# A change to a kernel

A Trainium2 kernel in Tile. Each change is traced through the code before it is run; then its result is given, and at the end why.

## The inputs

From the reference program:

~~~python
D_MODEL = 1024
BATCH = 1
SEQ = 1024
DEPTH = 1
ATT_HEADS = 8
ATT_KV_HEADS = 2
ATT_HEAD_DIM = 64
ATT_GROUP = ATT_HEADS // ATT_KV_HEADS
ATT_Q_DIM = ATT_HEADS * ATT_HEAD_DIM
ATT_KV_DIM = ATT_KV_HEADS * ATT_HEAD_DIM
WINDOW = 128
ATT_BLOCK = 128
ROPE_DIM = ATT_HEAD_DIM // 4
ROPE_THETA = 500000.0
GLA_HEADS = 4
GLA_KEY_DIM = D_MODEL // 2
GLA_VAL_DIM = D_MODEL
GLA_DK = GLA_KEY_DIM // GLA_HEADS
GLA_DV = GLA_VAL_DIM // GLA_HEADS
GLA_GATE_RANK = 16
GLA_GATE_NORM = 16.0
GLA_CHUNK = 64
N_EXPERTS = 16
EXPERT_FF = D_MODEL
CAPACITY_FACTOR = 2
PLE_DIM = 256
EPS = 1e-6
IN_SIZES = (ATT_Q_DIM, ATT_KV_DIM, ATT_KV_DIM,
            GLA_KEY_DIM, GLA_KEY_DIM, GLA_VAL_DIM, GLA_VAL_DIM,
            GLA_GATE_RANK, GLA_GATE_RANK, D_MODEL, D_MODEL)
IN_DIM = ATT_Q_DIM + 2 * ATT_KV_DIM + 2 * GLA_KEY_DIM + 2 * GLA_VAL_DIM + 2 * GLA_GATE_RANK + 2 * D_MODEL
kernel_name = "hybrid_swa_gla_ecmoe_block"
_drawn_inputs = setup_inputs
def setup_inputs(seed: int = 0) -> dict:
    key = jax.random.key(seed)
    ks = jax.random.split(key, 32)
    f32 = jnp.float32
    L, D = DEPTH, D_MODEL
    def w(k, shape, fan_in):
        return jax.random.normal(k, shape, f32) * (fan_in ** -0.5)
    def gain(k, shape):
        return 1.0 + 0.1 * jax.random.normal(k, shape, f32)
    x = jax.random.normal(ks[0], (BATCH, SEQ, D), f32)
    p = jax.random.normal(ks[1], (L, BATCH, SEQ, PLE_DIM), f32)
    offsets = jax.random.randint(ks[2], (BATCH, 1), 0, 1024, dtype=jnp.int32)
    positions = jnp.arange(SEQ, dtype=jnp.int32)[None, :] + offsets
    return {
        "x": x,
        "p": p,
        "positions": positions,
        "norm_mix": gain(ks[3], (L, D)),
        "w_in": w(ks[4], (L, D, IN_DIM), D),
        "gla_gate_up_fwd": w(ks[5], (L, GLA_GATE_RANK, GLA_KEY_DIM), GLA_GATE_RANK),
        "gla_gate_bias_fwd": 1.0 + 0.5 * jax.random.normal(ks[6], (L, GLA_KEY_DIM), f32),
        "gla_gate_up_bwd": w(ks[7], (L, GLA_GATE_RANK, GLA_KEY_DIM), GLA_GATE_RANK),
        "gla_gate_bias_bwd": 1.0 + 0.5 * jax.random.normal(ks[8], (L, GLA_KEY_DIM), f32),
        "attn_sink": 0.5 * jax.random.normal(ks[9], (L, ATT_HEADS), f32),
        "gla_norm": gain(ks[10], (L, GLA_VAL_DIM)),
        "w_branch_attn": w(ks[11], (L, ATT_Q_DIM, D), ATT_Q_DIM),
        "w_branch_gla": w(ks[12], (L, GLA_VAL_DIM, D), GLA_VAL_DIM),
        "w_out": w(ks[13], (L, D, D), D),
        "norm_ffn": gain(ks[14], (L, D)),
        "w_router": w(ks[15], (L, D, N_EXPERTS), D),
        "w_exp_gate": w(ks[16], (L, N_EXPERTS, D, EXPERT_FF), D),
        "w_exp_up": w(ks[17], (L, N_EXPERTS, D, EXPERT_FF), D),
        "w_exp_down": w(ks[18], (L, N_EXPERTS, EXPERT_FF, D), EXPERT_FF),
        "norm_ple": gain(ks[19], (L, D)),
        "w_ple_gate": w(ks[20], (L, D, D), D),
        "w_ple": w(ks[21], (L, PLE_DIM, D), PLE_DIM),
        "norm_final": gain(ks[22], (D,)),
    }
def setup_inputs(seed=0):
    import zlib
    import numpy as np
    out = dict(_drawn_inputs(seed))
    spreads = {}
    factors = {'attn_sink': 8.0, 'norm_ple': 3.221}
    for name, (base, spread) in spreads.items():
        noise = np.random.default_rng([zlib.crc32(name.encode()), seed]).standard_normal(out[name].shape)
        drawn = base * np.exp(spread * noise) if base else spread * noise
        out[name] = __import__('jax').numpy.asarray(drawn.astype(out[name].dtype))
    for name, factor in factors.items():
        out[name] = (out[name] * factor).astype(out[name].dtype)
    return out
~~~

## The kernel

This version passes the check below. Parts that the changes do not touch are left out, as marked.

~~~python
import math
from contextlib import ExitStack, contextmanager
from functools import partial
import concourse.bass as bass
import concourse.tile as tile
from concourse import mybir
from concourse._compat import with_exitstack
F32 = mybir.dt.float32
F32R = mybir.dt.float32r
BF16 = mybir.dt.bfloat16
I32 = mybir.dt.int32
U8 = mybir.dt.uint8
# ... lines 13 to 16 left out
X = mybir.AxisListType.X
T = 1024
NT = 8
D = 1024
KC = 8
# ... lines 22 to 26 left out
SIZE = {F32: 4, F32R: 4, I32: 4, BF16: 2, U8: 1}
class Lines:
    def __init__(self, pool, behind=0):
        self.pool, self.behind = pool, behind
    def tile(self, shape, dt, behind=0, **kw):
        n = math.prod(shape[1:])
        if self.behind:
            at = behind // SIZE[dt]
            t = self.pool.tile([shape[0], n + self.behind // SIZE[dt]], dt, **kw)[:, at:at + n]
            return self.shaped(t, shape)
        per = 128 // SIZE[dt]
        if n % per == 0:
            return self.pool.tile(shape, dt, **kw)
        return self.shaped(self.pool.tile([shape[0], -(-n // per) * per], dt, **kw)[:, 0:n], shape)
# ... lines 41 to 46 left out
def lines(pool, behind=0):
    with pool as p:
        yield Lines(p, behind)
# ... lines 50 to 56 left out
):
# ... lines 58 to 64 left out
    def pool(name, bufs=1, side=None, space=None, behind=0):
        kw = {}
        if side:
            kw["side"] = side
        if space is not None:
            kw["space"] = space
        if space != DRAM:
            kw["reuse_waits"] = "tile"
        made = tc.tile_pool(name=name, bufs=bufs, **kw)
        return made if space is not None or name == "small" else lines(made, behind)
    ctx.enter_context(tc.tile_pool(name="edge", bufs=1, side="right")).tile([128, 24], F32, name="edge")
    const = ctx.enter_context(pool("const"))
    small = ctx.enter_context(pool("small", bufs=3))
    ctx.enter_context(tc.tile_pool(name="edge_small", bufs=1)).tile([128, EDGE_SMALL], F32, name="edge_small")
# ... lines 79 to 81 left out
    BUFS = {"mm": 2, "tr": 2, "a": 2, "b": 2}
    def bank(tag="mm"):
        return ps.tile([128, 512], F32, tag=tag, name="ps_" + tag, bufs=BUFS[tag])
    def bcast_row(ap1d, n):
        return bass.AP(tensor=ap1d.tensor, offset=ap1d.offset, ap=[[0, 128], [1, n]])
    in_order, behind = [False], [None]
    def on_pe(ins):
        if in_order[0]:
            if behind[0] is not None:
                tc.add_manual_dep(ins.ins, behind[0].name,
                                  mybir.DependencyInfo(mybir.DependencyClass.NoSync, mybir.DependencyReason.DATA),
                                  reason="program order")
            behind[0] = ins.ins
        return ins
    def matmul(*args, **kw):
        return on_pe(nc.tensor.matmul(*args, **kw))
    def turn(*args):
        return on_pe(nc.tensor.transpose(*args))
    def split(hi, lo, src, eng=nc.vector):
        return nc.scalar.copy(hi, src), eng.tensor_sub(lo, src, hi)
# ... lines 102 to 105 left out
    def rstd_of(ssum, n, n_col=1, sp=None, eng=nc.vector):
        sp = sp or small
        shape = [128, n_col]
        v = sp.tile(shape, F32, name=f"rs_v{n_col}")
        eng.tensor_scalar(v, ssum, 1.0 / n, EPS, op0=ALU.mult, op1=ALU.add)
# ... lines 111 to 113 left out
        eng.tensor_scalar(y.bitcast(I32), t.bitcast(I32), -1.0, float(0x5F3759DF), op0=ALU.mult, op1=ALU.add)
        for c in (-3.0, -12.0, None):
# ... lines 116 to 120 left out
            if c is not None:
                eng.scalar_tensor_tensor(y, t, c, y, op0=ALU.add, op1=ALU.mult)
            else:
                eng.tensor_scalar(t, t, -0.5 / 4096, 1.5 / 16, op0=ALU.mult, op1=ALU.add)
                eng.tensor_mul(y, y, t)
        return y
    ident = const.tile([128, 128], F32, name="ident")
    nc.gpsimd.memset(ident, 1.0)
    nc.gpsimd.affine_select(ident, ident, pattern=[[1, 128]], compare_op=ALU.is_equal,
# ... lines 130 to 135 left out
    aT_h = aT_pool.tile([128, KC, T], F32R, name="aT_h")
    aT_l = aT_pool.tile([128, KC, T], F32R, name="aT_l")
    sinkb = const.tile([128, 8], F32, name="sinkb")
    cols = const.tile([128, 40], F32, name="cols")
    gnorm, nfcol, plcol, posc = cols[:, 0:8], cols[:, 16:24], cols[:, 24:32], cols[:, 32:40]
# ... lines 141 to 143 left out
    def small_constants(tmpc, after, behind):
# ... lines 145 to 149 left out
        nc.scalar.dma_start(sinkb, bcast_row(sink, 8))
# ... lines 151 to 153 left out
        pt = bank("a")
        turn(pt[:, 0:32], gst, ident[0:32, 0:32])
        turn(pt[:, 32:40], posf, ident[0:8, 0:8])
        nc.vector.tensor_copy(cols, pt[:, 0:40])
# ... lines 158 to 160 left out
        with tc.issue_after(behind):
            nc.vector.tensor_copy(identb, ident)
            nc.vector.tensor_scalar(bmask, jp, 0.0, None, op0=ALU.is_lt)
            nc.vector.tensor_scalar(tri, jp, 0.0, None, op0=ALU.is_ge)
            nc.vector.tensor_scalar(nsink, sinkb, -1.0, None, op0=ALU.mult)
    cosT = const.tile([128, 8, 8], F32, name="cosT")
    sinT = const.tile([128, 8, 8], F32, name="sinT")
    iot = const.tile([128, 128], BF16, name="iot")
    nc.gpsimd.iota(iot, pattern=[[1, 128]], base=1, channel_multiplier=0, allow_small_or_imprecise_dtypes=True)
    tok = const.tile([128, NT, 2], BF16, name="tok")
    nc.gpsimd.iota(tok[:, :, 0], pattern=[[128, NT]], base=0, channel_multiplier=0, allow_small_or_imprecise_dtypes=True)
    nc.gpsimd.iota(tok[:, :, 1], pattern=[[0, NT]], base=0, channel_multiplier=1, allow_small_or_imprecise_dtypes=True)
    posT = const.tile([128, NT, NE], BF16, name="posT")
    TOK = 192
    whl = ctx.enter_context(pool("whl", bufs=4, behind=256))
    def piece(loads, kc=KC, n=256, hl=None, cuts=1, eng=nc.vector, behind=0):
        raw = wraw.tile([128, kc, n], F32, tag="raw", name="raw")
        h, l = [(hl or whl).tile([128, kc, n], F32R, tag=x if hl else "hi", name=x, behind=behind)
                for x in ("wh", "wl")]
        for i in range(cuts):
            ks = slice(i * kc // cuts, (i + 1) * kc // cuts)
            for c0, ap in loads:
                nc.sync.dma_start(raw[:, ks, c0:c0 + ap.shape[1]], ap.rearrange("(c p) n -> p c n", p=128)[:, ks])
        for i in range(cuts):
            ks = slice(i * kc // cuts, (i + 1) * kc // cuts)
            split(h[:, ks], l[:, ks], raw[:, ks], eng[i] if type(eng) is tuple else eng)
        return h, l
    def proj_tok(ps_ap, w, t, c0, n):
        tt = slice(t * 128, (t + 1) * 128)
# ... lines 190 to 201 stand in the diff
    sg_d = dram.tile([2, D, T], F32, name="sg_d")
    m1_d = dram.tile([D, T], F32, name="m1_d")
    oT_d = dram.tile([D, T], F32, name="oT_d")
    b_d = dram.tile([4, 4, 128, 512], F32, name="b_d")
# ... lines 206 to 219 stand in the diff
                    nc.gpsimd.dma_start(sg_d[g, r0:r0 + 128, half * 512:half * 512 + 512], s1)
            if type(sg) is not list:
                nc.gpsimd.dma_start(sg_d[g, r0:r0 + 128].rearrange("p (h t) -> p h t", h=2), sg)
    sB = ExitStack()
    qtp = sB.enter_context(pool("qtp", bufs=NT))
    atA = sB.enter_context(pool("atA", bufs=2))
    gp = sB.enter_context(pool("gp"))
    new_sg = lambda: gp.tile([128, 2, 512], F32, tag="sgr", name="sgr", bufs=2)
    kT_h = atA.tile([128, 2, T], F32R, name="kT_h", bufs=1)
    kT_l = atA.tile([128, T], F32R, name="kT_l", bufs=1)
    va = atA.tile([128, NT, 128], F32, name="va", bufs=1)
    identb = atA.tile([128, 128], BF16, name="identb", bufs=1)
    amask = atA.tile([128, 2, 128], BF16, name="amask", bufs=1)
    nc.gpsimd.memset(amask, 0.0)
    nc.gpsimd.affine_select(amask[:, 0], amask[:, 0], pattern=[[1, 128]], compare_op=ALU.is_ge,
                            fill=-1e30, base=0, channel_multiplier=-1)
    nc.gpsimd.affine_select(amask[:, 1], amask[:, 1], pattern=[[-1, 128]], compare_op=ALU.is_ge,
                            fill=-1e30, base=0, channel_multiplier=1)
    nsink = atA.tile([128, 8], F32, name="nsink", bufs=1)
    def rope(dst, t, nh, pre):
        v = dst.rearrange("p (h d) -> p h d", d=64)
        t1, t2 = v[:, :, 0:8], v[:, :, 8:16]
        cs = cosT[:, t].unsqueeze(1).to_broadcast([128, nh, 8])
        sn = sinT[:, t].unsqueeze(1).to_broadcast([128, nh, 8])
        tm = [atA.tile([128, nh, 8], F32, name=f"{pre}{i}", bufs=1) for i in range(4)]
        nc.vector.tensor_tensor(tm[0], t1, cs, op=ALU.mult)
        nc.vector.tensor_tensor(tm[1], t2, sn, op=ALU.mult)
        nc.vector.tensor_tensor(tm[2], t2, cs, op=ALU.mult)
# ... lines 248 to 250 left out
    def kv_tile(t):
        pq = bank("mm")
        proj_tok(pq[:, 0:256], w_kv, t, 0, 256)
        nc.vector.tensor_copy(va[:, t], pq[:, 128:256])
        kt = atA.tile([128, 128], F32, name="kt", bufs=1)
        nc.scalar.copy(kt, pq[:, 0:128])
        rope(kt, t, 2, "rk")
        return kt
    def k_turned(t, kt):
        pt = bank("a")
        tt = slice(t * 128, (t + 1) * 128)
        turn(pt[:, 0:128], kt, ident)
        for g in range(2):
            r, o = [slice(i * 64, i * 64 + 64) for i in (g, 1 - g)]
            nc.scalar.copy(kT_h[r, g, tt], pt[r, 0:128])
            nc.gpsimd.tensor_copy(kT_h[o, g, tt], kT_h[r, g, tt])
            nc.vector.tensor_sub(kT_l[r, tt], pt[r, 0:128], kT_h[r, g, tt])
    qts, qT, w_q = [], {}, []
    def q_proj(t):
        qt = qtp.tile([128, 512], F32, name="qt")
        pq = bank("b")
        for g in range(2):
            proj_tok(pq[:, g * 256:(g + 1) * 256], w_q[g], t, 0, 256)
        nc.scalar.copy(qt.rearrange("p (c g d) -> p g c d", g=2, d=64),
                       pq.rearrange("p (g c d) -> p g c d", g=2, d=64))
        rope(qt, t, 8, "rq")
        qts.append(qt)
    with pool("wqp", behind=256) as wqp, pool("pro", bufs=2) as pro, pool("pro1") as pro1:
# ... lines 279 to 281 left out
        def load_x(t):
            xt = pro.tile([128, D], F32, name="xt", bufs=4)
            nc.sync.dma_start(xt, x[t * 128:(t + 1) * 128])
            xts.append(xt)
        load_x(0)
        nc.sync.dma_start(nmix, bcast_row(norm_mix, D))
        w_kv = piece([(0, w_in[:, C_KA:C_KA + 256])], cuts=2, eng=(nc.vector, nc.gpsimd), behind=TOK)
        load_x(1)
        w_q.append(piece([(0, w_in[:, 0:256])], cuts=2, behind=TOK))
        load_x(2)
        w_q.append(piece([(0, w_in[:, 256:512])], hl=wqp, cuts=2, behind=64))
        load_x(3)
        rs = {}
        def norm_tile(t):
            if t + 4 < NT:
                load_x(t + 4)
            if t in (0, 1, 2, 4, 6):
                grp = range(t, t + (2 if t > 1 else 1))
                for u in grp:
                    junk = pro.tile([128, D], F32, name="a")
                    nc.scalar.activation(junk, xts[u], AF.Square, accum_out=ss[:, u:u + 1])
# ... lines 303 to 308 left out
            else:
                for cs, eng in ((slice(0, 512), nc.vector), (slice(512, D), nc.gpsimd)):
                    eng.tensor_mul(a[:, cs], xts[t][:, cs], nmix[:, cs])
                diag = pro1.tile([128, 128], F32, name="diag")
                made = nc.vector.tensor_scalar(diag, ident, rs[t], None, op0=ALU.mult)
            for g in range(2):
                pt = bank("tr")
                for c in range(4):
                    o, i = slice(c * 128, (c + 1) * 128), slice((g * 4 + c) * 128, (g * 4 + c + 1) * 128)
                    if t:
                        turn(pt[:, o], a[:, i], ident)
# ... lines 320 to 322 left out
                turned = split(aT_h[sl], aT_l[sl], pt.rearrange("p (c t) -> p c t", c=4))[1]
# ... lines 324 to 327 left out
        def rotary():
# ... lines 329 to 336 left out
            nc.vector.tensor_scalar(nrd, ang, 1.0 / (2 * math.pi), MAGIC, op0=ALU.mult, op1=ALU.add)
            nc.vector.tensor_scalar(nrd, nrd, -MAGIC, None, op0=ALU.add)
            for c in (C1, C2, C3):
                nc.vector.scalar_tensor_tensor(ang, nrd, -c, ang, op0=ALU.mult, op1=ALU.add)
            nc.vector.tensor_scalar(ang, ang, 3.1415925, -3.1415925, op0=ALU.min, op1=ALU.max)
            nc.scalar.activation(sinT, ang, AF.Sin)
            nc.scalar.activation(cosT, ang, AF.Sin, scale=0.5)
            nc.vector.tensor_mul(cosT, cosT, cosT)
            nc.vector.tensor_scalar(cosT, cosT, -2.0, 1.0, op0=ALU.mult, op1=ALU.add)
# ... lines 346 to 360 left out
    def z_proj():
        with pool("zw") as zw:
            wz = zw.tile([128, KC, 32], F32, name="wz")
            nc.scalar.dma_start(wz, w_in[:, C_Z:C_Z + 32].rearrange("(c p) n -> p c n", p=128))
            wzp = zw.tile([128, KC, 64], F32R, name="wzp")
            split(wzp[:, :, 0:32], wzp[:, :, 32:64], wz)
            nc.gpsimd.memset(zT[96:128].bitcast(F32), 1.0)
            for half in range(2):
                hs = slice(half * 512, half * 512 + 512)
                pz = bank()
                for k in range(KC):
                    if k:
                        matmul(pz[0:32], wzp[:, k, 0:32], aT_l[:, k, hs], start=False, stop=False)
                    matmul(pz[0:64], wzp[:, k], aT_h[:, k, hs], start=k == 0, stop=k == KC - 1)
                    if k == 0:
                        matmul(pz[0:32], wzp[:, k, 0:32], aT_l[:, k, hs], start=False, stop=False)
                z2 = zw.tile([32, 512], F32, name="z2", bufs=2)
                nc.scalar.copy(z2, pz[32:64])
                z = zw.tile([32, 512], F32, name="z", bufs=2)
                nc.vector.tensor_add(z, z2, pz[0:32])
                nc.scalar.copy(zT[0:32, hs], z)
                nc.gpsimd.tensor_copy(zT[32:64, hs], zT[0:32, hs])
                nc.vector.tensor_sub(zT[64:96, hs], z, zT[0:32, hs])
            U0 = zw.tile([128, 2, 512], F32, name="U0")
            nc.gpsimd.memset(U0, 0.0)
            for d, (up, bias) in enumerate(((up_f, bias_f), (up_b, bias_b))):
                for b in range(3):
                    nc.scalar.dma_start(U0[b * 32 + d * 16:b * 32 + d * 16 + 16, d], up)
                for b in range(2):
                    nc.scalar.dma_start(U0[96 + b:97 + b, d], bias.unsqueeze(0))
            nc.scalar.copy(U, U0)
# ... lines 392 to 398 left out
            nc.vector.tensor_scalar(him, lowm, -1.0, 1.0, op0=ALU.mult, op1=ALU.add)
            nc.vector.tensor_copy(U[32:64], ul[32:64])
            nc.vector.tensor_scalar(ul[96:128], ul[96:128], lowm[96:128], None, op0=ALU.mult)
            nc.vector.scalar_tensor_tensor(U[96:128], U[96:128].bitcast(F32), him[96:128], ul[96:128],
                                           op0=ALU.mult, op1=ALU.add)
    gate_proj(0, 0, new_sg)
    z_proj()
    with pool("lp") as lp:
        one = lp.tile([128, 128], F32, name="one")
        nc.gpsimd.memset(one, 1.0)
        for h in range(4):
            if h:
                gate_proj(0, h, new_sg)
            lt = lp.tile([128, 4, 512], F32, name="lt", bufs=2)
            lm = lp.tile([128, 4, 512], F32, name="lm", bufs=2)
            for u in (3, 2, 1, 0):
                pp = bank("a")
# ... lines 416 to 420 left out
            nc.scalar.activation(lt, lt, AF.Exp, scale=-1.0)
            nc.scalar.activation(lt, lt, AF.Ln, bias=1.0)
            mid = small.tile([128, 4, 2, 2], F32, name="mid")
            for u in (3, 2, 1, 0):
                nc.vector.tensor_sub(lt[:, u], lm[:, u], lt[:, u])
                for c in range(4):
                    ls = slice(c * 128, c * 128 + 128)
                    a, b = lm[:, u, ls], lt[:, u, ls]
                    if c >= 2:
                        a, b = a[:, ::-1], b[:, ::-1]
                    nc.vector.tensor_tensor_scan(a, one, b, 0.0, op0=ALU.mult, op1=ALU.add)
                bc = lm[:, u].rearrange("p (c l) -> p c l", l=128)
                md = mid[:, u].rearrange("p d c -> p (d c)")
                nc.vector.tensor_copy(md, bc[:, :, 63])
                nc.gpsimd.tensor_tensor(bc, bc, md.unsqueeze(2).to_broadcast([128, 4, 128]), op=ALU.subtract)
                nc.gpsimd.dma_start(b_d[h, u], lm[:, u])
            nc.scalar.activation(em[:, h].rearrange("p d (u c) -> p d u c", c=2),
                                 mid.rearrange("p u d c -> p d u c"), AF.Exp, scale=1.0 / 16)
    sU.close()
    ap2 = sB.enter_context(pool("at2", bufs=2))
    def q_tile(t):
        pt = bank("tr")
        for c in range(4):
            turn(pt[:, c * 128:(c + 1) * 128], qts[t][:, c * 128:(c + 1) * 128], ident)
        qhl = ap2.tile([128, 2, 4, 128], F32R, name="qT")
        pt = pt.rearrange("p (c t) -> p c t", c=4)
        for g in range(2):
            r, o = [slice(i * 64, i * 64 + 64) for i in (g, 1 - g)]
            nc.scalar.copy(qhl[r, g], pt[r])
# ... lines 450 to 490 stand in the diff
            rd = small.tile([128, 2, 2], F32, name="rd")
            nc.vector.tensor_add(rd, den, es)
            nc.vector.reciprocal(rd, rd)
            for g in range(2):
# ... lines 495 to 553 stand in the diff
    g2 = sC.enter_context(pool("g2"))
    gnh = g2.tile([128, 8], F32, name="gnh")
    nc.vector.tensor_scalar(gnh, gnorm, 0.5, None, op0=ALU.mult)
    def gla_head(h):
        hc = slice(h * 128, (h + 1) * 128)
        w_v = piece([(0, w_in[:, C_VG + h * 256:C_VG + (h + 1) * 256])], behind=TOK)
        v_h = g2.tile([128, NT, 256], F32R, name="v_h")
        v_l = g1.tile([128, NT, 256], F32R, name="v_l")
        for u in range(4):
            pv = bank().rearrange("p (a n) -> p a n", a=2)
            for a in range(2):
                proj_tok(pv[:, a], w_v, 2 * (3 - u) + a, 0, 256)
            tt = slice(2 * (3 - u), 2 * (3 - u) + 2)
            split(v_h[:, tt], v_l[:, tt], pv)
        w_qk = piece([(0, w_in[:, C_QG + h * 128:C_QG + (h + 1) * 128]),
                      (128, w_in[:, C_KG + h * 128:C_KG + (h + 1) * 128])])
        egm = g2.tile([128, 2, 8], F32, name="egm", bufs=2)
        Q = {}
        def half_qk(half):
            qr = g1.tile([128, 512], F32, name="qr")
            kr = g1.tile([128, 512], F32, name="kr")
            pq = bank()
            proj_T(pq, w_qk, half, 0)
            nc.scalar.mul(qr, pq, 128.0 ** -0.5)
            pk = bank()
            proj_T(pk, w_qk, half, 128)
            nc.scalar.copy(kr, pk)
            return qr, kr
        def quarter(u, qr, kr):
# ... lines 583 to 588 left out
            nc.scalar.activation(ep, bd, AF.Exp, scale=1.0 / 16)
            nc.scalar.activation(en, bd, AF.Exp, scale=-1.0 / 16)
            cs = slice(2 * u, 2 * u + 2)
            epc = ep.rearrange("p d (c l) -> p d c l", l=128)
            nc.vector.tensor_copy(egm[:, 0, cs], epc[:, 0, :, 127])
            nc.vector.tensor_copy(egm[:, 1, cs], epc[:, 1, :, 0])
# ... lines 595 to 598 left out
            split(qf[0], qf[1], ep[:, 0])
            split(qb[0], qb[1], ep[:, 1])
            pt = bank("tr")
            for i in range(4):
                turn(pt[:, i * 128:(i + 1) * 128],
                                    en.rearrange("p d l -> p (d l)")[:, i * 128:(i + 1) * 128], ident)
# ... lines 605 to 607 left out
            split(ktk[0], ktk[1], pt4)
# ... lines 609 to 611 left out
        def state(prev, f, kv):
# ... lines 613 to 615 left out
            else:
                nc.vector.scalar_tensor_tensor(w, prev[0], prev[1], kv, op0=ALU.mult, op1=ALU.add)
# ... lines 618 to 631 left out
        def intra(u):
            ensure(u)
            _, _, ep, en, _ = Q[u]
            pa = bank("a").rearrange("p (d c l) -> p d c l", d=2, c=2)
# ... lines 636 to 640 left out
            nc.scalar.copy(am, pa[:, 0])
# ... lines 642 to 645 left out
            split(amh, aml, am)
            AM[u] = amh, aml
        intra(3)
        for u in (3, 2, 1, 0):
            qf, qb, _, _, ktk = Q[u]
            amh, aml = AM[u]
            po = bank("b").rearrange("p (a n) -> p a n", a=2)
            for j in (1, 0):
# ... lines 654 to 656 left out
                pk = bank("a").rearrange("p (d n) -> p d n", d=2)
                if n > 0:
                    mm3(pk[:, 1], ktk[0][:, 1, j], ktk[1][:, 1, j], v_h[:, n], v_l[:, n], True, True)
                    ensure((n - 1) // 2)
                    f = small.tile([128, 1], F32, name="fb")
                    nc.vector.tensor_mul(f, egm[:, 1, n:n + 1], em[:, h, 1, n - 1:n])
                    st, sp = state(st, f, pk[:, 1])
                if n < 7:
                    mm3(pk[:, 0], ktk[0][:, 0, j], ktk[1][:, 0, j], v_h[:, n], v_l[:, n], True, True)
                    nc.scalar.copy(kvf[:, n], pk[:, 0])
                if j == 0 and u:
                    intra(u - 1)
                mm3(po[:, j], amh[:, j], aml[:, j], v_h[:, n], v_l[:, n], True, old is None)
                if old is not None:
                    mm3(po[:, j], qb[0][:, ls], qb[1][:, ls], old[0], old[1], False, True)
            nc.scalar.copy(oa[:, 2 * u:2 * u + 2], po)
        w_r = piece([(0, w_in[:, C_RG + h * 256:C_RG + (h + 1) * 256])])
        w_g = gate_piece(1, 3) if h == 3 else None
        st, sp = None, None
        for n in range(1, 8):
            f = small.tile([128, 1], F32, name="ff")
            nc.vector.tensor_mul(f, egm[:, 0, n - 1:n], em[:, h, 0, n:n + 1])
            st, sp = state(st, f, kvf[:, n - 1])
            po = bank("b")
            qf = Q[n // 2][0]
            ls = slice((n % 2) * 128, (n % 2) * 128 + 128)
            mm3(po[:, 0:256], qf[0][:, ls], qf[1][:, ls], sp[0], sp[1], True, True)
            nc.vector.tensor_add(oa[:, n], po[:, 0:256], oa[:, n])
        rT = g2.tile([128, 2, T], F32, name="rT")
        for c in range(2):
            for half in range(2):
                pr = bank()
                proj_T(pr, w_r, half, c * 128)
                th = g2.tile([128, 512], F32, name="th")
                nc.scalar.activation(th, pr, AF.Tanh, scale=0.5)
                nc.vector.scalar_tensor_tensor(rT[:, c, half * 512:half * 512 + 512], th, 1.0, pr,
                                               op0=ALU.add, op1=ALU.mult)
        dst = rT if h < 3 else wraw.tile([128, 2, T], F32, tag="raw", name="raw")
        ss = small.tile([128, NT], F32, name="ss8")
        for n in range(NT):
            jk = g2.tile([128, 256], F32, tag="am", name="jk")
            nc.scalar.activation(jk, oa[:, n], AF.Square, accum_out=ss[:, n:n + 1])
# ... lines 699 to 701 left out
        for c in range(2):
            for half in range(2):
                pt = bank("tr")
                for i in range(4):
                    turn(pt[:, i * 128:(i + 1) * 128],
                                        oa[:, half * 4 + i, c * 128:(c + 1) * 128], ident)
                hs = slice(half * 512, half * 512 + 512)
                nc.vector.scalar_tensor_tensor(dst[:, c, hs], pt, gnh[:, 2 * h + c:2 * h + c + 1], rT[:, c, hs],
# ... lines 710 to 723 left out
    def parts(raw, shape, pools, eng=nc.vector):
        hi, lo = [slot(p, shape, F32R) for p in pools]
        nc.scalar.copy(hi, raw)
# ... lines 727 to 737 left out
    def mpiece(w, k0, c0, rawp, pools, eng=nc.vector, gain=None, queue=nc.sync):
        raw = loaded(rawp, (4, 512), w[k0 * 128:(k0 + 4) * 128, c0:c0 + 512], queue)
# ... lines 740 to 748 left out
    def bg_load(q, p):
        return loaded(p, (KC, 256), w_bg[:, q * 256:(q + 1) * 256])
    bg = [parts(bg_load(0, rawX), (KC, 256), LL)]
    oT = []
    for h, rp in enumerate((rawX, wraw, rawX)):
        oT.append(parts(loaded(rp, (2, T), oT_d[h * 256:(h + 1) * 256]), (2, T), AA if h < 2 else (rawB, rawB)))
    after_oT = last_load[0]
    oT.append(parts(oT_last, (2, T), (rawE, rawE)))
    with pool("sgp", bufs=2, side="right") as sgp:
        gate_proj(1, 3, lambda: [sgp.tile([128, 512], F32, name="sgh") for _ in range(2)], w_g)
# ... lines 759 to 762 left out
    mT = [slot(rawC, (KC, 256)) for _ in range(4)]
    for q in range(4):
        if q + 1 < 4:
            bg.append(parts(bg_load(q + 1, wraw if q == 0 else rawX), (KC, 256), LL))
        wh, wl = bg[q]
        rows = slice(q * 256, q * 256 + 256)
        sg2, m12, pms = [], [], {}
        for half in range(2):
            hs = slice(half * 512, half * 512 + 512)
            sg = mg.tile([128, 2, 512], F32, name="sg2")
            m1 = mg.tile([128, 2, 512], F32, name="m1r")
            with tc.issue_after(after_oT):
                nc.sync.dma_start(sg, sg_d[1, rows, hs].rearrange("(c p) t -> p c t", p=128))
                nc.sync.dma_start(m1, m1_d[rows, hs].rearrange("(c p) t -> p c t", p=128))
            sg2.append(sg)
            m12.append(m1)
        groups = [(half, c) for half in range(2) for c in range(2)]
        if q == 0:
            order = [(k, g) for k in range(KC) for g in groups]
        else:
            order = [(k, (half, c)) for half in range(2) for k in range(KC) for c in range(2)]
        for k, (half, c) in order:
            if k == 0:
                pms[half, c] = bank("b" if half else "mm")
            hs = slice(half * 512, half * 512 + 512)
            cs = slice(c * 128, c * 128 + 128)
            mm3(pms[half, c], wh[:, k, cs], wl[:, k, cs], oT[k // 2][0][:, k % 2, hs], oT[k // 2][1][:, k % 2, hs],
                k == 0, k == KC - 1)
            if k == KC - 1:
                sg = sg2[half][:, c]
                nc.vector.scalar_tensor_tensor(sg, sg, 1.0, pms[half, c], op0=ALU.add, op1=ALU.mult)
                for i in range(2):
                    ts = slice(i * 256, i * 256 + 256)
                    nc.vector.tensor_add(mT[2 * half + i][:, 2 * q + c], sg[:, ts], m12[half][:, c, ts])
# ... lines 797 to 810 left out
    wr = o1.tile([128, KC, 32], F32, name="wr")
# ... lines 812 to 814 left out
    for k in range(KC):
# ... lines 816 to 820 left out
    top, b1, b2, part, other = [o1.tile([128, 128], F32, name=x) for x in ("top", "b1", "b2", "part", "other")]
    for z in (*[cand[t] for t in (0, 4, 6, 7)], other):
        nc.gpsimd.memset(z, 0.0)
    def largest(src, dst, n):
        for r in range(n // 8):
            m8 = dst[:, 8 * r:8 * r + 8]
            nc.vector.max(m8, src)
            if r < n // 8 - 1:
                nc.vector.match_replace(out=src, in_to_replace=m8, in_values=src, imm_value=-1.0)
# ... lines 830 to 847 left out
    def beside(src, n, pairs):
        for a, b in pairs:
            nc.vector.tensor_copy(other[a * 32:a * 32 + 16, 0:n], src[b * 32:b * 32 + 16, 0:n])
    def sorted_tiles(t):
# ... lines 852 to 859 left out
        return joined(b1[0:80, 0:2 * n], part[0:80, 0:n], other[0:80, 0:n], b2[0:80, 0:2 * n])
# ... lines 861 to 863 left out
    def four_tiles():
        s = sorted_tiles(0)
        beside(s, 128, ((0, 1), (2, 3)))
        s = merged(s[0:80], other[0:80], slice(0, 80), b2)
        beside(s, 128, ((0, 2),))
        merged(s[0:NE], other[0:NE], slice(0, NE), top)
    def two_tiles():
        s = sorted_tiles(4)
        beside(s, 128, ((0, 2),))
        s = merged(s[0:NE], other[0:NE], slice(0, NE), b2)
        merged(top[0:NE], s, slice(0, NE), top)
    def one_tile(t):
        s = sorted_tiles(t)
        beside(s, 64, ((0, 2),))
        return joined(cand[0][0:NE], s[0:NE, 0:64], other[0:NE, 0:64], top2[0:NE])
    top2 = o1.tile([128, 128], F32, name="top2")
    def msplit(t):
        hl = slot(rawB, (2, KC, 128), F32R)
        split(hl[:, 0], hl[:, 1], mT[t // 2][:, :, t % 2 * 128:t % 2 * 128 + 128])
# ... lines 883 to 886 left out
    def p_turned(raw, pT):
        for g in range(2):
            pt = bank("tr")
            for c in range(4):
                turn(pt[:, c * 128:(c + 1) * 128],
                                    raw[:, 2 * g + c // 2, c % 2 * 128:c % 2 * 128 + 128], ident)
            sl = slice(2 * g, 2 * g + 2)
            split(pT[:, 0, sl], pT[:, 1, sl], pt.rearrange("p (t c k) -> p t c k", t=2, c=2))
    def p_product(pw, pT, wp, i, halves=range(2)):
        for c in halves:
            cc = slice(c * 512, c * 512 + 512)
            po = bank("b")
            for k in range(2):
                mm3(po, pT[:, 0, i, k], pT[:, 1, i, k], wp[0][:, k, cc], wp[1][:, k, cc], k == 0, k == 1)
            nc.scalar.mul(pw[:, i % 2, cc], po, 0.5)
    hts, rss, logits, hl = {}, {}, {}, {0: msplit(0)}
    def w_half(t, c, between):
# ... lines 904 to 911 left out
        po = bank("mm")
        for k in range(KC):
            if k in between:
                between[k]()
            w = wo[k // 4, c]
            mm3(po, mh[:, k], ml[:, k], w[0][:, k % 4], w[1][:, k % 4], k == 0, k == KC - 1)
        cc = slice(c * 512, c * 512 + 512)
        nc.vector.scalar_tensor_tensor(ht[:, cc], po, 0.5, ht[:, cc], op0=ALU.mult, op1=ALU.add)
        if c == 1:
            nc.gpsimd.dma_start(h_d[tt], ht)
            ss = small.tile([128, 1], F32, name="ss")
            junk = o2.tile([128, D], BF16, name="junk", bufs=1)
            nc.scalar.activation(junk, ht, AF.Square, accum_out=ss)
            rss[t] = rstd_of(ss, D)
    hTs = {}
    def h_turned(t):
        hT = hTs[t] = o2.tile([128, KC, 128], F32, name="hT", bufs=1)
        for g in range(2):
            pt = bank("tr")
            for c in range(4):
                turn(pt[:, c * 128:(c + 1) * 128],
                                    hts[t][:, (g * 4 + c) * 128:(g * 4 + c + 1) * 128], ident)
            nc.scalar.copy(hT[:, g * 4:g * 4 + 4], pt.rearrange("p (c t) -> p c t", c=4))
    def router(t):
        hT = hTs[t]
        pl = bank("a")
        for k in range(KC):
# ... lines 939 to 941 left out
        nc.scalar.copy(lg4, pl[:, 0:128])
    def affinities(t):
        rs = rss[t]
        pa = bank("a")
        turn(pa[:, 0:128], logits[t], ident)
        lg = small.tile([128, NE], F32, name="lg")
        nc.vector.tensor_reduce(lg, pa[:, 0:128].rearrange("p (g e) -> p e g", g=4)[:, 0:NE], axis=X, op=ALU.add)
        nmx = small.tile([128, 1], F32, name="nmx1")
        nc.vector.tensor_reduce(nmx, lg, axis=X, op=ALU.max, negate=True)
        nc.vector.tensor_mul(nmx, nmx, rs)
        aff = affA[:, t]
        den = small.tile([128, 1], F32, name="den1")
        nc.scalar.activation(aff, lg, AF.Exp, bias=nmx, scale=rs, accum_out=den)
        rd = small.tile([128, 1], F32, name="rd1")
        nc.vector.reciprocal(rd, den)
        nc.vector.tensor_scalar(aff, aff, rd, None, op0=ALU.mult)
    def aff_turned(t):
        nonlocal placed
        aff, rs = affA[:, t], rss[t]
        pa = bank("a")
        turn(pa[0:NE, 0:128], aff, ident)
        n = 128 // cut[t]
        for q in range(cut[t]):
# ... lines 965 to 967 left out
            else:
                placed = nc.scalar.copy(to, by).ins
# ... lines 970 to 981 left out
    in_order[0] = True
    for t in range(NT):
        was = [{}, {}]
        if t:
            was = [{3: partial(h_turned, t - 1), 6: partial(router, t - 1)},
                   {1: partial(affinities, t - 1), (3 if t > 5 else 7): partial(aff_turned, t - 1)}]
# ... lines 988 to 992 left out
        if t == 5:
            pT = slot(rawC, (2, 4, 2, 128), F32R)
            p_turned(p_raw, pT)
    def p_half(n):
# ... lines 997 to 1000 left out
        p_product(pw, pT, wp, i, (c,))
# ... lines 1002 to 1015 left out
    nc.vector.tensor_reduce(cg[:, 0:1], gtl[:, 0], axis=X, op=ALU.min)
    nc.vector.tensor_scalar(gtl[:, 1], gtl[:, 0], cg[:, 0:1], None, op0=ALU.is_gt)
    nc.vector.tensor_reduce(cg[:, 1:2], gtl[:, 1], axis=X, op=ALU.add)
    pt = bank("a")
    for i in range(2):
        turn(pt[:, i * NE:(i + 1) * NE], cg[:, i:i + 1].to_broadcast([NE, 128]), ident[0:NE, 0:NE])
# ... lines 1022 to 1027 left out
    pr = bank("a")
# ... lines 1029 to 1039 left out
    nc.vector.tensor_tensor(sl1, pr[:, 1], thr[:, 1:2].to_broadcast([128, NT, NE]), op=ALU.add)
    nc.vector.tensor_tensor(sl1, sl1, msk[:, 1], op=ALU.mult)
    nc.vector.tensor_tensor(posT, sl0, sl1, op=ALU.add)
    st = {}
    idxs = eg.tile([128, NE], I32, name="idxs", bufs=1)
    def tokens(e):
# ... lines 1046 to 1048 left out
        pi = bank("a")
# ... lines 1050 to 1052 left out
        ins = nc.vector.tensor_scalar(idx, pi[:, 0:1], pi[:, 1:2], None, op0=ALU.add).ins
        st[e] = dict(idx=idx)
        return ins
    def gather(e):
        xg = st[e]["xg"] = eg.tile([128, TW], F32, name="xg", bufs=1)
        return nc.gpsimd.indirect_dma_start(
            out=xg, out_offset=None, in_=xn_d[:, :],
            in_offset=bass.IndirectOffsetOnAxis(ap=st[e]["idx"][:, 0:1], axis=0)).ins
# ... lines 1061 to 1071 left out
    def turned(src, th, tl, g, tag):
        pt = bank(tag)
        for c in range(4):
            turn(pt[:, c * 128:(c + 1) * 128],
                                      src[:, (g * 4 + c) * 128:(g * 4 + c + 1) * 128], ident)
        return split(th[:, g * 4:g * 4 + 4], tl[:, g * 4:g * 4 + 4], pt.rearrange("p (c t) -> p c t", c=4))
    def quarter_of(po, src, w, q):
# ... lines 1079 to 1081 left out
        hi, lo = [slot(rawE if n % 3 == 2 else whl, (2, D), F32R) for _ in range(2)]
        with ExitStack() as es:
# ... lines 1084 to 1086 left out
            lo_ins[0] = split(hi, lo, raw)[1].ins
# ... lines 1088 to 1095 left out
    def hl_pair(po, name, **kw):
        return [po.tile([128, KC, 128], F32R, name=name + x, **kw) for x in ("_h", "_l")]
# ... lines 1098 to 1101 left out
    def begin(e):
        st[e]["xt"] = hl_pair(e2, "xt")
        col = st[e]["col"] = eg.tile([128, NE + 1], F32, name="col", bufs=NE)
        for g in range(2):
            here, _ = turned(st[e]["xg"], *st[e]["xt"], g, "a")
        with tc.issue_after(here.ins):
            nc.scalar.copy(col, st[e]["xg"][:, D:TW])
    def gate(e, after):
        s = st[e]
        s["hid"] = e2.tile([128, D], F32, name="hid")
        pg = two_banks()
# ... lines 1113 to 1146 left out
    def tokens_of(e, after=None):
# ... lines 1148 to 1150 left out
    def ahead(e):
        if e < NE:
            begin(e)
        if e + 1 < NE:
            gather(e + 1)
# ... lines 1156 to 1167 left out
    in_order[0] = False
# ... lines 1169 to 1174 left out
    pT = next_slot((2, 4, 2, 128), F32R)
# ... lines 1176 to 1185 left out
    def rows(src, t, n=2):
# ... lines 1187 to 1204 left out
        pt = bank("tr")
# ... lines 1206 to 1216 left out
        nc.scalar.activation(junk, ht, AF.Square, accum_out=ss)
# ... lines 1218 to 1221 left out
    def ple(t):
# ... lines 1223 to 1228 left out
        for i, (c0, n) in enumerate(groups):
            po = bank("mm")
            for k in range(KC):
                w = wg[k // 4, c0 // 512]
                ws = slice(c0 % 512, c0 % 512 + n)
                mm3(po[:, 0:n], nT[0][:, k], nT[1][:, k], w[0][:, k % 4, ws], w[1][:, k % 4, ws], k == 0, k == KC - 1)
            cc = slice(c0, c0 + n)
            sg = f2.tile([128, 512], F32, name="sg3")[:, 0:n]
# ... lines 1237 to 1240 left out
        sm = small.tile([128, 1], F32, name="ssm")
# ... lines 1242 to 1258 left out
def kernel(**inputs):
# ... lines 1260 to 1265 left out
    arrays, args = {}, []
    for name in _INS:
        a = _np.ascontiguousarray(inputs[name])
        arrays[f"in_{name}_dram"] = a
        args.append(nc.dram_tensor(f"in_{name}_dram", a.shape, _mybir.dt.from_np(a.dtype), kind="ExternalInput").ap())
    for i, (shape, dtype) in enumerate(_OUTS):
        dt = _mybir.dt.from_np(_np.dtype(dtype))
        args.append(nc.dram_tensor(f"out_{i}_dram", shape, dt, kind="ExternalOutput").ap())
# ... lines 1274 to 1278 left out
~~~

## The check

Each version is built for the chip and then run in the instruction-level simulator with its race detector on. The run must end, and the outputs must be finite and agree with the reference within bounds. A version can fail by a data race, a semaphore race, a deadlock, NaN or inf, wrong values, a read of memory that it has not written, or a refusal by the build. The simulator fills memory that was never written with NaN and refuses most reads of bytes that still belong to an earlier tile. Tile gives a tile its slot at its first write; tiles of one tag take their slots in the order in which the code first writes them, while other ready work may be reordered; a deadlock over slots is found when the kernel is built.

## Change 1, to the kernel above

~~~diff
--- before.py
+++ after.py
@@ -190,12 +190,16 @@
         for k in range(KC):
             mm3(ps_ap, aT_h[:, k, tt], aT_l[:, k, tt], w[0][:, k, c0:c0 + n], w[1][:, k, c0:c0 + n],
                 k == 0, k == KC - 1)
-    def proj_T(ps_ap, w, half, c0, src=None, nk=KC):
+    def proj_T(*args, **kw):
+        for _ in steps_T(*args, **kw):
+            pass
+    def steps_T(ps_ap, w, half, c0, src=None, nk=KC):
         sh, sl = src or (aT_h, aT_l)
         tt = slice(half * 512, half * 512 + 512)
         for k in range(nk):
             mm3(ps_ap, w[0][:, k, c0:c0 + 128], w[1][:, k, c0:c0 + 128], sh[:, k, tt], sl[:, k, tt],
                 k == 0, k == nk - 1)
+            yield
     sZ = ExitStack()
     zp = sZ.enter_context(pool("zp"))
     em = zp.tile([128, 4, 2, 8], F32, name="em")
@@ -206,14 +210,19 @@
     def gate_piece(g, q):
         base = (C_GA, C_GG)[g]
         return piece([(0, w_in[:, base + q * 256: base + (q + 1) * 256])])
-    def gate_proj(g, q, new, w=None, cols=range(2)):
+    def gate_proj(*args, **kw):
+        for _ in gate_steps(*args, **kw):
+            pass
+    def gate_steps(g, q, new, w=None, ahead=None):
         w = w or gate_piece(g, q)
-        for c in cols:
+        for c in range(2):
+            if c and ahead:
+                ahead()
             r0 = (q * 2 + c) * 128
             sg = new()
             for half in range(2):
                 pg = bank("mm")
-                proj_T(pg, w, half, c * 128)
+                yield from steps_T(pg, w, half, c * 128)
                 s1 = sg[half] if type(sg) is list else sg[:, half]
                 nc.scalar.activation(s1, pg, AF.Tanh, scale=0.5)
                 if type(sg) is list:
@@ -450,41 +459,41 @@
             nc.vector.tensor_sub(qhl[o, g], pt[r], qhl[r, g])
         qT[t] = qhl
     atT = {}
-    def attn_block(b):
+    S = {}
+    def around(b):
         lo_b, hi_b = max(0, b - 1), min(NT - 1, b + 1)
-        nk = hi_b - lo_b + 1
-        if b % 4 == 0:
-            atT[b // 4] = (ap2.tile([128, 4, 512], F32R, name="atT_h", bufs=1),
-                           ap2.tile([128, 4, 512], F32R, name="atT_l", bufs=1))
-        ah, al = atT[b // 4]
-        qhl = qT[b]
-        ks = slice(lo_b * 128, (hi_b + 1) * 128)
+        return lo_b, hi_b - lo_b + 1
+    sinks = [v.rearrange("p (g c) -> p g c", g=2) for v in (sinkb, nsink)]
+    def scores(i, c):
+        b, cp = i // 2, i % 2
+        lo_b, nk = around(b)
+        qhl, hc = qT[b], 2 * cp + c
+        ks = slice(lo_b * 128, (lo_b + nk) * 128)
         n = nk * 128
-        sinks = [v.rearrange("p (g c) -> p g c", g=2) for v in (sinkb, nsink)]
-        for cp in range(2):
+        if c == 0:
+            S[i] = ([[None] * 2 for _ in range(2)], small.tile([128, 2, 2], F32, name="nmx"),
+                    small.tile([128, 2, 2], F32, name="den"))
+        sm, nmx, den = S[i]
+        pss = [bank("a") for _ in range(2)]
+        for g in range(2):
+            matmul(pss[g][:, 0:n], qhl[:, g, hc], kT_h[:, g, ks], start=True, stop=False)
+        for g in range(2):
+            r = slice(g * 64, g * 64 + 64)
+            matmul(pss[g][:, 0:n], qhl[r, g, hc], kT_l[r, ks], start=False, stop=False)
+        for g in range(2):
+            if b > 0:
+                matmul(pss[g][:, 0:128], identb, amask[:, 0], start=False, stop=b == NT - 1)
+            if b < NT - 1:
+                matmul(pss[g][:, n - 128:n], identb, amask[:, 1], start=False, stop=True)
+        for g in range(2):
+            sm[g][c] = ap2.tile([128, 384], F32, name="sm", bufs=8)
+            nm = nmx[:, g, c:c + 1]
+            nc.vector.tensor_reduce(nm, pss[g][:, 0:n], axis=X, op=ALU.max, negate=True)
+            nc.vector.tensor_scalar(nm, nm, 0.125, sinks[1][:, g, hc:hc + 1], op0=ALU.mult, op1=ALU.min)
+            nc.scalar.activation(sm[g][c][:, 0:n], pss[g][:, 0:n], AF.Exp, bias=nm, scale=0.125,
+                                 accum_out=den[:, g, c:c + 1])
+        if c == 1:
             cs = slice(2 * cp, 2 * cp + 2)
-            sm = [[ap2.tile([128, 384], F32, name="sm", bufs=6) for _ in range(2)] for _ in range(2)]
-            nmx = small.tile([128, 2, 2], F32, name="nmx")
-            den = small.tile([128, 2, 2], F32, name="den")
-            for c in range(2):
-                hc = 2 * cp + c
-                pss = [bank("a") for _ in range(2)]
-                for g in range(2):
-                    matmul(pss[g][:, 0:n], qhl[:, g, hc], kT_h[:, g, ks], start=True, stop=False)
-                for g in range(2):
-                    r = slice(g * 64, g * 64 + 64)
-                    matmul(pss[g][:, 0:n], qhl[r, g, hc], kT_l[r, ks], start=False, stop=False)
-                for g in range(2):
-                    if b > 0:
-                        matmul(pss[g][:, 0:128], identb, amask[:, 0], start=False, stop=b == NT - 1)
-                    if b < NT - 1:
-                        matmul(pss[g][:, n - 128:n], identb, amask[:, 1], start=False, stop=True)
-                for g in range(2):
-                    nm = nmx[:, g, c:c + 1]
-                    nc.vector.tensor_reduce(nm, pss[g][:, 0:n], axis=X, op=ALU.max, negate=True)
-                    nc.vector.tensor_scalar(nm, nm, 0.125, sinks[1][:, g, hc:hc + 1], op0=ALU.mult, op1=ALU.min)
-                    nc.scalar.activation(sm[g][c][:, 0:n], pss[g][:, 0:n], AF.Exp, bias=nm, scale=0.125,
-                                         accum_out=den[:, g, c:c + 1])
             es = small.tile([128, 2, 2], F32, name="es")
             nc.vector.tensor_add(es, sinks[0][:, :, cs], nmx)
             nc.scalar.activation(es, es, AF.Exp)
@@ -495,59 +504,130 @@
                 for c in range(2):
                     nc.vector.tensor_scalar(sm[g][c][:, 0:n], sm[g][c][:, 0:n], rd[:, g, c:c + 1],
                                             None, op0=ALU.mult)
-            po = bank("b")[:, 0:256]
-            for j in range(nk):
-                pt = bank("tr")
-                for g in range(2):
-                    for c in range(2):
-                        o = (g * 2 + c) * 128
-                        turn(pt[:, o:o + 128], sm[g][c][:, j * 128:(j + 1) * 128], ident)
-                pT = ap2.tile([128, 512], F32, name="PT", bufs=3)
-                nc.scalar.copy(pT, pt)
-                for g in range(2):
-                    r = slice(g * 64, g * 64 + 64)
-                    matmul(po[r], va[:, lo_b + j, r], pT[:, g * 256:g * 256 + 256],
-                                     start=j == 0, stop=j == nk - 1)
-            qs = slice((b % 4) * 128, (b % 4) * 128 + 128)
-            split(ah[:, cs, qs], al[:, cs, qs], po.rearrange("p (c t) -> p c t", c=2))
-    n_m1 = [0]
-    def m1_half(half, q):
+    def weighted(i, between):
+        b, cp = i // 2, i % 2
+        lo_b, nk = around(b)
+        sm = S.pop(i)[0]
+        po = bank("b")[:, 0:256]
+        pTs = {}
+        def sm_turned(j):
+            pt = bank("tr")
+            for g in range(2):
+                for c in range(2):
+                    o = (g * 2 + c) * 128
+                    turn(pt[:, o:o + 128], sm[g][c][:, j * 128:(j + 1) * 128], ident)
+            pTs[j] = ap2.tile([128, 512], F32, name="PT", bufs=3)
+            nc.scalar.copy(pTs[j], pt)
+        sm_turned(0)
+        sm_turned(1)
+        for j in range(nk):
+            between(j)
+            for g in range(2):
+                r = slice(g * 64, g * 64 + 64)
+                matmul(po[r], va[:, lo_b + j, r], pTs[j][:, g * 256:g * 256 + 256], start=j == 0, stop=j == nk - 1)
+            if j + 2 < nk:
+                sm_turned(j + 2)
+        cs = slice(2 * cp, 2 * cp + 2)
+        if b // 4 in atT:
+            at_split(b, cs, po.rearrange("p (c t) -> p c t", c=2))
+        else:
+            if cp == 0:
+                whole[b] = qtp.tile([128, 512], F32, name="qt")
+            kept[b, cp] = whole[b][:, cp * 256:cp * 256 + 256]
+            nc.scalar.copy(kept[b, cp], po)
+    kept, whole = {}, {}
+    def at_split(b, cs, src):
+        ah, al = atT[b // 4]
+        qs = slice((b % 4) * 128, (b % 4) * 128 + 128)
+        split(ah[:, cs, qs], al[:, cs, qs], src)
+    def at_half(half):
+        atT[half] = (ap2.tile([128, 4, 512], F32R, name="atT_h", bufs=1),
+                     ap2.tile([128, 4, 512], F32R, name="atT_l", bufs=1))
+        for (b, cp), v in kept.items():
+            at_split(b, slice(2 * cp, 2 * cp + 2), v.rearrange("p (c t) -> p c t", c=2))
+    def m1_piece(q):
         wba_v = w_ba.rearrange("(g c d) n -> g d c n", g=2, d=64)
-        hs = slice(half * 512, half * 512 + 512)
         raw = wraw.tile([128, 4, 512], F32, tag="raw", name="raw")
         for g in range(2):
             nc.sync.dma_start(raw[g * 64:(g + 1) * 64], wba_v[g][:, :, q * 512:(q + 1) * 512])
         wh, wl = [whl.tile([128, 4, 512], F32R, tag="hi", name=x) for x in ("wh", "wl")]
         split(wh, wl, raw)
-        for c2 in range(2):
-            n_m1[0] += 1
-            if n_m1[0] % 3:
+        return wh, wl
+    m1_sg, m1_at = [], [0]
+    def m1_gate():
+        n = m1_at[0]
+        if n < 8:
+            half, r0 = n // 4, n % 4 * 256
+            hs = slice(half * 512, half * 512 + 512)
+            if n % 3:
                 sg = gp.tile([128, 2, 512], F32, tag="sgr", name="sgr", bufs=2)
             else:
                 sg = ap2.tile([128, 2, 512], F32, name="sgm", bufs=1)
+            nc.sync.dma_start(sg, sg_d[0, r0:r0 + 256, hs].rearrange("(c p) t -> p c t", p=128))
+            m1_sg.append(sg)
+            m1_at[0] += 1
+    def m1_steps(half, q, w, ahead=None):
+        hs = slice(half * 512, half * 512 + 512)
+        for c2 in range(2):
+            if c2 and ahead:
+                ahead()
+            if m1_at[0] != 4:
+                m1_gate()
+            sg = m1_sg.pop(0)
             rows = slice(q * 512 + c2 * 256, q * 512 + c2 * 256 + 256)
-            nc.sync.dma_start(sg, sg_d[0, rows, hs].rearrange("(c p) t -> p c t", p=128))
             for c in range(2):
                 pm = bank("mm")
-                proj_T(pm, (wh, wl), 0, (c2 * 2 + c) * 128, src=atT[half], nk=4)
+                yield from steps_T(pm, w, 0, (c2 * 2 + c) * 128, src=atT[half], nk=4)
                 nc.vector.scalar_tensor_tensor(sg[:, c], sg[:, c], 1.0, pm, op0=ALU.add, op1=ALU.mult)
             nc.gpsimd.dma_start(m1_d[rows, hs].rearrange("(c p) t -> p c t", p=128), sg)
-    def half_gate(b):
-        if b % 2:
-            half_w[0] = gate_piece(1, b // 2)
-        gate_proj(1, b // 2 if b % 2 else b // 2 - 1, new_sg, half_w[0], (1 - b % 2,))
-    half_w = [None]
+    jobs = [("g", 0), ("g", 1), ("m", 0, 0), ("m", 0, 1), ("g", 2), ("m", 1, 0), ("m", 1, 1)]
+    ws = {}
+    def prepare(n):
+        if n < len(jobs):
+            kind, *at = jobs[n]
+            ws[n] = gate_piece(1, at[0]) if kind == "g" else m1_piece(at[1])
+            if n in (2, 5):
+                m1_gate()
+    def all_steps():
+        for n, (kind, *at) in enumerate(jobs):
+            ahead = partial(prepare, n + 1)
+            yield from gate_steps(1, at[0], new_sg, ws[n], ahead) if kind == "g" else m1_steps(*at, ws[n], ahead)
+    others = all_steps()
+    n_other, first_m1, second = [0], 64, 96
+    def other(n, upto=160):
+        for _ in range(n):
+            if n_other[0] < (upto if 0 in done else first_m1):
+                next(others, None)
+                n_other[0] += 1
+                if n_other[0] == second:
+                    at_half(1)
+    done = set()
+    prepare(0)
+    at_half(0)
+    in_order[0] = True
     q_tile(0)
-    for b in range(NT):
-        if b + 1 < NT:
-            q_tile(b + 1)
-        attn_block(b)
-        if 0 < b < 7:
-            half_gate(b)
-        if b > 5:
-            m1_half(0, b - 6)
-    m1_half(1, 0)
-    m1_half(1, 1)
+    other(1)
+    scores(0, 0)
+    other(3)
+    scores(0, 1)
+    other(2)
+    units = 2 * NT
+    for i in range(units):
+        if i + 1 < units:
+            scores(i + 1, 0)
+            other(4)
+            scores(i + 1, 1)
+        def between(j):
+            other(1, 125)
+            if j == 1 and i % 2 == 0 and i + 2 < units:
+                q_tile(i // 2 + 1)
+        weighted(i, between)
+        if i == NT - 1:
+            done.add(0)
+        other(1, 125)
+    for _ in others:
+        pass
+    in_order[0], behind[0] = False, None
     sB.close()
     sC = ExitStack()
     g1 = sC.enter_context(pool("g1"))
~~~

### Trace

1. Hunks in order.
 - `proj_T` becomes a wrapper over the generator `steps_T`, which yields after each k. It touches the caller's `mm` bank.
 - `gate_proj` wraps `gate_steps`: `cols` goes, `ahead` comes, with tags `sgr`, `mm`, `hi`, `raw`.
 - `attn_block` is cut into `scores(i, c)` and `weighted(i, between)`. Tag `sm` goes from 6 to 8 buffers; `nmx`, `den` are made at c == 0; banks `a`, `tr`, `b`; `kept`/`whole` use tag `qt`.
 - `at_split` and `at_half` handle `atT_h`, `atT_l` (one buffer each).
 - `m1_half` becomes `m1_piece`, `m1_gate`, `m1_steps`, with tags `raw`, `hi`, `sgr`, `sgm`.
 - A new driver has `jobs`, `prepare`, `other`, `between`, and TensorE is put in program order by `in_order[0] = True`.

2. Step counts against the constants `first_m1, second = 64, 96` and `upto=160`. A gate job yields 2 c × 2 halves × 8 = 32. An m1 job yields 2 c2 × 2 c × 4 = 16. Cumulative totals are g0 32, g1 64, m(0,0) 80, m(0,1) 96, g2 128, m(1,0) 144, m(1,1) 160. All three constants agree.

3. Can m1 of half 0 read `atT[0]` before blocks 0 to 3 are written? Run `other`: 1+3+2 = 6 before the loop. Units 0 and 1 (nk = 2) add 4+2+1 = 7 each, to 20. Units 2 to 6 add 4+3+1 = 8 each, to 60. Unit 7: `other(4)` reaches 64 and the rest is capped by `upto if 0 in done else first_m1`. `done.add(0)` follows `weighted(7)`, which is b = 3, cp = 1. The 65th step, the first m1 matmul, therefore comes after all eight `at_split` calls of half 0, and Tile orders the data. Closed.

4. Where does `at_half(1)` fall? After unit 7 the count is 65; units 8, 9, 10 give 73, 81, 89. Unit 11: `other(4)` gives 93, and `between(0..2)` gives 96 at j = 2. The 96th yield sits after the last matmul of m(0,1), so every reader of `atT[0]` is already traced and the single buffer can be released without needing a later matmul. At that point `kept` holds (4,0), (4,1), (5,0). Unit 11 itself then tests `if b // 4 in atT` after its loop and writes (5,1) directly. Units 12 to 15 also write directly. The count goes 97, 105, 113, then unit 14 (nk = 2) 120, unit 15 (no `other(4)`) 123. m(1,0) starts at step 129, in the final `for _ in others`, after all blocks 4 to 7. No block is lost and none is read unwritten.

5. The `kept` tiles: `whole[b] = qtp.tile([128, 512], F32, name="qt")` makes the 9th and 10th tiles of a tag with 8 buffers. They need qts[0] and qts[1], last read by the turns of `q_tile(0)` and `q_tile(1)`, issued at the start and in unit 0. The first writes come in units 8 and 10. `kept[5,1]` is never written, but it never enters `kept` either. The copy from `po` is ScalarE PSUM to SBUF fp32, legal. In `split` the VectorE subtract now has two SBUF inputs, both starting at partition 0, so the quadrant condition of the Trainium skill's VectorE page does not arise.

6. `sm`: four tiles per unit, units i and i+1 live together, eight buffers. `scores(i+1, 0)` writes over unit i-1, whose turns were issued in `weighted(i-1)`, earlier in TensorE order. With 6 buffers this would cycle; with 8 it does not. `nmx` and `den` have three small buffers, two units at most live. `for c in range(2)` rebinds the argument c, but only inside `if c == 1`, after its last use.

7. `qT` has two buffers. `q_tile(i // 2 + 1)` runs in even units at j = 1, and nk is at least 2, so it always runs. At i = 2, q_tile(2) takes qT[0]'s slot, last read by `scores(1, 1)` in unit 0. qT[2] is first read by `scores(4, 0)` in unit 3. At i = 12 it makes q_tile(7); at i = 14 the guard stops it. Good.

8. Do program order and the PSUM buffers form a cycle? `tr`: sm_turned(0), sm_turned(1), then matmul j = 0, sm_turned(2), q_tile, matmul j = 1. Each bank is freed by copies into `PT` (three buffers), and a reused `PT` slot belongs to matmuls already issued. q_tile frees through `qhl`, shown free in step 7. `a`: two banks per `scores` call, freed by reduce and exp, which need `sm`, `nmx` and `den` slots. `b`: one per unit, two buffers, freed by the split or the copy. `mm`: only the side jobs, freed by tanh or the m1 multiply. No edge points to a later matmul.

9. Interleaving accumulation groups: the side group keeps its own `mm` bank while attention uses `a`, `tr`, `b`. The Trainium skill's PSUM page says a first_mm clears only its bank and quadrants. In `po` the two g groups lie on partitions 0-63 and 64-127, different quadrants. No clearing across groups.

10. Weights: tag `hi` has four buffers, two per piece. `prepare(n + 1)` runs halfway through job n, so it takes job n-1's slots, whose matmuls are all issued. Job 0's come from `prepare(0)`. Names and shapes match what is read: `[128, 8, 256]` and `[128, 4, 512]`.

11. `m1_gate` sequence: prepare(2) makes n = 0 (`sgm`). Job 2 makes 1, 2 and pops 0, 1; job 3 makes 3 (`sgm`), pops 2, then `m1_at[0] != 4` blocks the next and pops 3. prepare(5) makes 4; job 5 makes 5 and 6, pops 4 and 5; job 6 makes 7, pops 6, then n = 8 makes nothing and pops 7. Rows: n = 4 is half 1, row 0, matching m(1,0) c2 = 0; the others match likewise.

12. Does `sgr` (two buffers) lock up? The order is job 4 c0, n = 4, job 4 c1, n = 5, n = 7. When n = 4 loads, n = 1 and 2 are stored or about to be, by earlier matmuls. Job 4 c1 needs job 4 c0's store. n = 5 needs at worst the store of n = 4, whose matmuls do not wait on n = 5. n = 6 on `sgm` waits for n = 3's store, traced in job 3. No cycle. sg_d[0] was written by the four earlier `gate_proj(0, ...)`, and Tile orders the DRAM reads behind those stores.

13. Names: `other` is rebound later to a tile, but only after its last call, and `beside` runs after that. `behind[0]` is reset to None, so the later program-order section starts clean. `gate_proj(1, 3, ..., w_g)` still passes w as the fourth argument. `mm3`'s body is left out, so its use of `matmul` is not visible; data dependencies hold either way.

14. Space: `sm` grows by 2 × 1536 = 3072 bytes per partition. The total cannot be formed from the printed lines, since `eg`-like and left-out pools are unseen. `lp` (over 32 KiB) is closed before `at2` opens.

15. Weighing: no ordering, slot or index fault found. The riskiest new access is `atT[1]` written into the single `atT_h` buffer, closed by `if n_other[0] == second` at exactly 96. What is left is the 3 KiB growth and unseen lines. The forecast is a pass.

Verdict before the run: it passes the check (chance of passing: 83 in 100).

### Result

The version passed the check.

## Why change 1 passed

A near version read memory that it had not written, or went out of bounds:

~~~text
RuntimeError: Attempt to read data for sbuf tensor qt_3382 (id: 368) accessed memory that's potentially conflicting with
  - qt_477 (line 39, id: 84)
~~~

From that version to this one:

~~~diff
--- before.py
+++ after.py
@@ -533,7 +533,8 @@
         else:
             if cp == 0:
-                kept[b] = qtp.tile([128, 512], F32, name="qt")
-            nc.scalar.copy(kept[b][:, cp * 256:cp * 256 + 256], po)
-    kept = {}
+                whole[b] = qtp.tile([128, 512], F32, name="qt")
+            kept[b, cp] = whole[b][:, cp * 256:cp * 256 + 256]
+            nc.scalar.copy(kept[b, cp], po)
+    kept, whole = {}, {}
     def at_split(b, cs, src):
         ah, al = atT[b // 4]
@@ -543,6 +544,6 @@
         atT[half] = (ap2.tile([128, 4, 512], F32R, name="atT_h", bufs=1),
                      ap2.tile([128, 4, 512], F32R, name="atT_l", bufs=1))
-        for b, v in kept.items():
-            at_split(b, slice(0, 4), v.rearrange("p (c t) -> p c t", c=4))
+        for (b, cp), v in kept.items():
+            at_split(b, slice(2 * cp, 2 * cp + 2), v.rearrange("p (c t) -> p c t", c=2))
     def m1_piece(q):
         wba_v = w_ba.rearrange("(g c d) n -> g d c n", g=2, d=64)
@@ -625,5 +626,6 @@
             done.add(0)
         other(1, 125)
-    other(160)
+    for _ in others:
+        pass
     in_order[0], behind[0] = False, None
     sB.close()
~~~

The easiest place to break is the moment `at_half(1)` runs. The counts are 65 after unit 7, then 73, 81 and 89 after units 8, 9 and 10. Unit 11 adds 4 (93), and `between(0)`, `between(1)`, `between(2)` bring 96, so `if n_other[0] == second` fires inside `weighted(11)`, before its output is copied. At that moment block 5 has only its cp 0 half. `kept[b, cp] = whole[b][:, cp * 256:cp * 256 + 256]` records finished halves only, and `at_half` splits (4,0), (4,1) and (5,0). Unit 11 then finds `b // 4 in atT` and splits its half straight from `po`.

The near version keyed `kept` by block and ran `at_split(b, slice(0, 4), ...)` over all 512 columns. Columns 256 to 511 of block 5 had not been written. With eight `qt` slots, those bytes still counted as an earlier tile's, which the message reports as `qt_3382` against `qt_477`. The reading instruction is likely the `split` in `at_split`; the message does not name it. The deciding rule, no read of bytes that still belong to an earlier tile, comes from the check and the message; the timing comes from the code.

On a chip. No chip run of this version is shown, and a pass in the simulator leaves that open.

The trace in hindsight. The forecast was right. Step 4 decided it: its count puts `at_half(1)` at `between(2)` of unit 11 with only three halves kept, and step 5 adds that (5,1) "never enters `kept`". The recount agrees.

Step 6 is false in "With 6 buffers this would cycle": the matmuls of `scores(i+1, 1)` need only the `a` banks, freed by the exps of `scores(i+1, 0)`, which fill tiles five and six. The turns of unit i follow and free slots, so the printed edges show no cycle.

Step 15 ranked the `atT_h` slot first, while the near failure lay in the half-kept block. Steps 13 (`mm3`) and 14 (space) rested on left-out lines; the pass settles both for the check.

To carry over. When a counter-driven side job starts a bulk copy inside another loop, count the exact trip at which it fires and list which parts of each staging tile are written then. A copy taken mid-block must cover only the finished parts.
